# Latent attention, two MLPs and a state-space mixer over 256 tokens

A Trainium2 kernel in Tile, and a series of changes to it. Each change is traced through the code, then its result is given.

The kernel runs 256 tokens through latent attention, an MLP, a state-space layer and a second MLP, with weights streamed by `Flow` and split into high and low halves for the matmuls. In the attention part the loop over eight two-head units interleaves projections, transposes, scores, softmax and output products. `Banks` deals eight one-slot PSUM pools in rotation: `hold` takes two pools out of the rotation for an accumulator, and `release` puts them back after the last reader has been written in the code. `manual_schedule` keeps the PE instructions in code order, while Tile orders the other engines by data dependencies and slot releases. A tile therefore gets its bank only when every access to the previous tile of that bank is done.

## The inputs

The reference program's inputs, by name, type and shape:

~~~text
x: float32 [1, 256, 2048]
positions: int32 [1, 256]
mix_norm_g: float32 [2, 2048]
mlp_norm_g: float32 [2, 2048]
mlp_w_in: float32 [2, 2048, 8192]
mlp_w_out: float32 [2, 8192, 2048]
mla_w_in: float32 [1, 2048, 1088]
mla_q_norm_g: float32 [1, 512]
mla_w_uq: float32 [1, 512, 3072]
mla_kv_norm_g: float32 [1, 512]
mla_w_ukv: float32 [1, 512, 4096]
mla_qk_norm_q: float32 [1, 192]
mla_qk_norm_k: float32 [1, 192]
mla_w_o: float32 [1, 2048, 2048]
ssm_w_in: float32 [1, 2048, 10304]
ssm_conv_w: float32 [1, 4, 6144]
ssm_conv_b: float32 [1, 6144]
ssm_dt_bias: float32 [1, 64]
ssm_a_log: float32 [1, 64]
ssm_d: float32 [1, 64]
ssm_norm_g: float32 [1, 4096]
ssm_w_out: float32 [1, 4096, 2048]
~~~

## The kernel

This version passes the check below. Parts that the changes do not touch are left out, as marked.

~~~python
import math
from contextlib import ExitStack
import numpy as np
import concourse.bacc as bacc
import concourse.bass as bass
import concourse.tile as tile
from concourse import bass_utils, mybir
F32 = mybir.dt.float32
F32R = mybir.dt.float32r
I32 = mybir.dt.int32
AF = mybir.ActivationFunctionType
ALU = mybir.AluOpType
AX = mybir.AxisListType
PSUM = bass.MemoryType.PSUM
P = 128
S = 256
D = 2048
FF = 8192
EPS = 1e-6
HEADS = 16
UNITS = 8
HD = 192
GROUPS = 8
SCALE = HD ** -0.5
NEG = -1.0e30
LEAST = -3.0e38
MAGIC = 12582912.0
C_ID, C_G0, C_GQ, C_GK, C_MQ, C_TRI, C_SEL = 0, 128, 144, 336, 528, 656, 784
C_INV, C_DTB, C_ALOG, C_CW, C_CB, C_DSK, C_END = 848, 880, 944, 1008, 1200, 1248, 1312
# ... lines 30 to 40 left out
class Unit:
    def __init__(self, key, nk, n, loads, make):
        self.key, self.nk, self.n, self.loads, self.make = key, nk, n, loads, make
class Load:
    def __init__(self, pool, src):
        self.pool, self.src, self.tile = pool, src, None
class Flow:
    def __init__(self, nc, pools, seq, ahead):
        self.nc, self.pools, self.ahead = nc, pools, ahead
        self.units = [u for entry in seq for u in entry(self)]
        self.loaded, self.done, self.at = 0, 0, 0
        self.split = {}
    def fetch(self, ld, cuts=None, beside=None):
        n = ld.src.shape[-1]
        ld.tile = self.pools[ld.pool].tile([P, 1024], F32, tag=ld.pool, name=f"w{ld.pool}{self.loaded}")
# ... lines 56 to 59 left out
    def load(self, upto, cuts=None, beside=None):
        while self.loaded < min(upto, len(self.units)):
            for ld in self.units[self.loaded].loads:
                self.fetch(ld, cuts, beside)
            self.loaded += 1
    def halves(self, raw, n, step=None):
        nc = self.nc
        h = self.pools["wh"].tile([P, 1024], F32R, tag="wh", name=f"wh{self.done}")
        lo = self.pools["wl"].tile([P, 1024], F32R, tag="wl", name=f"wl{self.done}")
# ... lines 69 to 73 left out
    def narrow_halves(self, raw):
        nc = self.nc
        out = []
        for q, p in enumerate(("wh", "wl")):
            t = self.pools[p].tile([P, 1024], F32R, tag=p, name=f"{p}{self.done}")
# ... lines 79 to 89 left out
    def next(self, key):
# ... lines 91 to 94 left out
        self.at += 1
        return u, self.split.pop(j)
    def more(self, key):
        return self.at < len(self.units) and self.units[self.at].key == key
    def piece(self, key):
        while True:
            u, (h, lo) = self.next(key)
            n = u.nk * u.n
# ... lines 103 to 107 left out
def classical(key, src, nk=4, n=512):
    def units(flow):
# ... lines 110 to 113 left out
        for k in range(0, nk, 2):
            ld = Load("raw", src[:, k * n:(k + 2) * n])
            first = key == ("ain", "c", 0)
            out.append(Unit(key, 2, n, [ld], lambda ld=ld, f=first: flow.halves(ld.tile, 2 * n, 512 if f else None)))
        return out
    return units
def part(key, src):
    def units(flow):
        ld = Load("raw", src)
        return [Unit(key, 2, 512, [ld], lambda: flow.halves(ld.tile, 1024))]
    return units
def seven(layer, p, src):
    state = {}
    def quarter(d, i, j):
        return src[2 * i + d // 2, 2 * p + j][:, (d % 2) * 1024:(d % 2) * 1024 + 1024]
    def unit(flow, name, d):
# ... lines 130 to 133 left out
        def make():
            if name == "N7":
# ... lines 136 to 139 left out
                return out
            if name == "N5" and d not in LATE5:
                add("b12", "b11", "b12")
                return halves("b12")
# ... lines 144 to 149 left out
        def load(k, pool, q):
            st[k] = Load(pool, quarter(d, *q))
            return st[k]
        loads = {"M1": lambda: [load("b11", "rx", (0, 0))],
                 "N7": lambda: [load("b12", B12, (0, 1)), load("b22", "raw", (1, 1))],
                 "M2": lambda: [load("M2", "raw", (1, 0))], "N3": lambda: [load("N3", "raw", (1, 1))]}
        return Unit(("s", layer, p, name, d), 2, 512, loads.get(name, list)(), make)
    return unit
class Banks:
    name = "bank"
    def __init__(self, pools):
        self.free = list(pools)
    def tile(self, *a, **kw):
        self.free.append(self.free.pop(0))
        return self.free[-1].tile(*a, **kw)
    def hold(self, name):
        pools, self.free = self.free[:2], self.free[2:]
        return pools, [p.tile([P, 512], F32, tag=self.name, name=f"{name}{i}") for i, p in enumerate(pools)]
class Trunk:
    def __init__(self, tc, ctx, d, out):
        self.tc, self.nc, self.d, self.out = tc, tc.nc, d, out
        nc = self.nc
        pool = lambda name, bufs, **kw: ctx.enter_context(tc.tile_pool(name=name, bufs=bufs, **kw))
        self.c = pool("const", 1)
        self.st = pool("stat", 24)
        self.res = pool("res", 1)
        self.xtp = pool("xt", 8)
        self.k4 = pool("k4", 8)
        self.s2 = pool("s2", 8)
        self.gb = pool("gb", 2)
        self.wp = {"raw": pool("raw", 6), "wh": pool("wh", 4), "wl": pool("wl", 4)}
        self.queue, self.pump = [], None
        self.nsm = 0
        self.uid = 0
    def name(self, s):
        self.uid += 1
        return f"{s}_{self.uid}"
    def banks(self, ctx, *sizes):
        pools = [ctx.enter_context(self.tc.tile_pool(name=name, bufs=n, space=PSUM, reuse_waits="tile"))
                 for name, n in zip(("acc", "sm", "yp"), sizes)]
        self.acc, self.sm, self.yp = pools + pools[-1:] * (3 - len(pools))
    def ps(self, pool, name):
        return pool.tile([P, 512], F32, tag=pool.name, name=self.name(name))
    def later(self, n, fn):
        self.queue.append([n, fn])
    def tick(self):
        ready = []
# ... lines 197 to 204 left out
    def drain(self):
        while self.queue:
            self.tick()
    def stat(self, n):
        return self.st.tile([P, 16], F32, tag="st", name=self.name("st"))[:, :n]
    def scratch(self):
        return self.s2.tile([P, 512], F32, tag="s2", name=self.name("s2"))
    def acc_tile(self):
        return self.ps(self.acc, "acc")
    def bank(self, wide=True):
        if wide == "acc":
            return self.acc_tile()
        self.nsm += 1
        if wide and self.nsm % 2:
            return self.ps(self.yp, "yp")
        return self.ps(self.sm, "sm")
    def ktile(self, pool, dt=F32R):
        return pool.tile([P, 4, 256], dt, tag=pool.name, name=self.name(pool.name))
    def rsqrt(self, ssq, n, width, eps=EPS, scale=None):
# ... lines 224 to 229 left out
        return r
    def square_sum(self, src, acc, scale=1.0):
        n = src.shape[-1]
        junk = self.scratch()
        self.nc.scalar.activation(junk[:, :n], src, AF.Square, scale=scale, accum_out=acc)
    def split_out(self, h, lo, src):
        self.nc.scalar.activation(h, src, AF.Copy)
        self.nc.vector.tensor_tensor(lo, src, h.bitcast(F32), ALU.subtract)
    def transposes(self, src, h, lo, t, wide=True):
        sl = slice(t * P, (t + 1) * P)
        self.transposed(src, h[:, :, sl], lo[:, :, sl], wide)
    def transposed(self, src, h, lo, wide=True):
        b = self.bank(wide)
        for j in range(4):
            self.nc.tensor.transpose(b[:, j * P:(j + 1) * P], src[:, j * P:(j + 1) * P], self.ident)
        self.split_out(h, lo, b.rearrange("p (k n) -> p k n", k=4))
    def block(self, keys, lhs, n=512, accs=None, first=True, last=True, mid=()):
        nc = self.nc
        if accs is None:
            accs = [self.acc_tile() for _ in range(2)]
        kt = 0
        for ik, key in enumerate(keys):
            for nk, wh, wl, end in self.flow.piece(key):
                en = last and ik == len(keys) - 1 and end
                for q in range(nk):
                    for t in range(2):
                        ah, al = lhs(kt + q, t)
                        nc.tensor.matmul(accs[t][:, :n], ah, wh[:, q, :], start=first and kt + q == 0, stop=False)
                        nc.tensor.matmul(accs[t][:, :n], al, wh[:, q, :], start=False, stop=False)
                for q in range(nk):
                    for t in range(2):
                        nc.tensor.matmul(accs[t][:, :n], lhs(kt + q, t)[0], wl[:, q, :], start=False, stop=en and q == nk - 1)
                kt += nk
                if not end:
                    for fn in mid:
                        fn()
            self.tick()
        return accs
    def products(self, accs, key, lhs, kt, first, last):
        nc = self.nc
        u, (h, lo) = self.flow.next(key)
# ... lines 271 to 278 left out
    def narrow_block(self, key, tiles, then, lag=1):
# ... lines 280 to 295 left out
        self.tick()
    def from_tiles(self, tiles, off=0):
        def lhs(kt, t):
            h, lo = tiles[(kt + off) // 4]
            sl = slice(t * P, (t + 1) * P)
            return h[:, (kt + off) % 4, sl], lo[:, (kt + off) % 4, sl]
        return lhs
    def boundary_begin(self, gain, by_tile=False):
        self.nx = {} if by_tile else [None] * 4
        self.by_tile = by_tile
        self.nx_ssq = self.stat(8)
        self.nx_gain = gain
    def gain_tile(self, src):
        t = self.gb.tile([P, 512], F32, tag="gb", name=self.name("gb"))
        self.nc.sync.dma_start(t, src)
        return t
    def finalize(self, nb, accs, wide=True):
        nc = self.nc
        g = self.gain_tile(self.nx_gain[nb])
        if not self.by_tile:
            self.nx[nb] = (self.ktile(self.xtp), self.ktile(self.xtp))
        elif nb % 2 == 0:
            for t in range(2):
                self.nx[nb // 2, t] = [self.ktile(self.xtp).rearrange("p a b -> p (a b)").rearrange("p (k n) -> p k n", n=P)
                                       for _ in range(2)]
        for t in range(2):
            if self.by_tile:
                h, lo = (v[:, 4 * (nb % 2):4 * (nb % 2) + 4] for v in self.nx[nb // 2, t])
            else:
                h, lo = (v[:, :, t * P:(t + 1) * P] for v in self.nx[nb])
            x = self.x[t][nb]
            nc.vector.tensor_tensor(x, accs[t], x, ALU.add)
            xg = self.scratch()
            nc.vector.tensor_tensor(xg, x, g, ALU.mult)
            self.square_sum(x, self.nx_ssq[:, t * 4 + nb:t * 4 + nb + 1])
            self.later(0, lambda h=h, lo=lo, xg=xg: self.transposed(xg, h, lo, wide))
    def boundary_end(self):
        self.xT = self.nx
        self.set_rstd(self.nx_ssq)
# ... lines 335 to 344 left out
    def add_residual(self, nb, accs):
        for t in range(2):
            x = self.x[t][nb]
            self.nc.vector.tensor_tensor(x, accs[t], x, ALU.add)
    def start(self, seq):
        nc, d = self.nc, self.d
        self.flow = Flow(nc, self.wp, seq, (6, 3))
        cst = self.c.tile([P, C_END], F32, name="cst")
        self.cst = cst
        self.ident = cst[:, C_ID:C_ID + P]
        self.mhalf = self.c.tile([P, 16], F32, name="mhalf")
        warm = self.s2.tile([P, 512], F32R, tag="s2", name="warm")
        nc.vector.memset(warm.bitcast(F32), 1.0)
        bank = self.ps(self.sm, "warmed")
        for _ in range(WARM):
            nc.tensor.matmul(bank, warm[:, :P], warm, start=True, stop=True)
        nc.gpsimd.memset(self.mhalf, -0.5)
        nc.scalar.dma_start(cst[:, C_G0:C_GQ], d["cst"][:, C_G0:C_GQ])
        nc.scalar.activation(self.stat(1), self.mhalf[:, :1], AF.Copy)
        raws = [self.ktile(self.k4, F32) for _ in range(4)]
        parts = [(0, slice(k, k + 1)) for k in range(4)] + [(1, slice(0, 2)), (1, slice(2, 4)), (2, slice(0, 4)), (3, slice(0, 4))]
        def some_x():
            j, k = parts.pop(0)
            nc.sync.dma_start(raws[j][:, k], d["xT"][j][:, k])
        self.flow.load(2, ((0, 512), (512, 1024)), some_x)
        for u in range(3, 7):
            some_x()
            self.flow.load(u)
        self.pos = self.c.tile([P, 2], I32, name="pos")
        self.x = [[self.res.tile([P, 512], F32, name=f"x{t}{n}") for n in range(4)] for t in range(2)]
        self.rs_pool = [self.c.tile([P, 4], F32, name=f"rs{i}") for i in range(2)]
        self.phase = 0
        self.xT = [(self.ktile(self.xtp), self.ktile(self.xtp)) for _ in range(4)]
        def split_x(j, ks):
            h, lo = self.xT[j]
            for k in ks:
                g = cst[:, C_G0 + 4 * j + k:C_G0 + 4 * j + k + 1]
                if (j, k) == (0, 0):
                    nc.vector.tensor_scalar(h[:, k], raws[j][:, k], g, None, ALU.mult)
                else:
                    nc.scalar.activation(h[:, k], raws[j][:, k], AF.Copy, scale=g)
                nc.vector.scalar_tensor_tensor(lo[:, k], raws[j][:, k], g, h[:, k].bitcast(F32), ALU.mult, ALU.subtract)
        split_x(0, (0,))
        self.flow.convert(1)
        split_x(0, (1, 2))
        self.flow.convert(2)
        split_x(0, (3,))
        self.flow.load(7)
        nc.sync.dma_start(cst[:, :C_G0], d["cst"][:, :C_G0])
        nc.sync.dma_start(cst[:, C_GQ:], d["cst"][:, C_GQ:])
        nc.sync.dma_start(self.pos, d["pos"])
        split_x(1, range(4))
        ssq = self.stat(8)
        self.later(0, lambda: split_x(2, range(4)))
        self.later(1, lambda: split_x(3, range(4)))
        def stats(n):
            for t in range(2):
                nc.sync.dma_start(self.x[t][n], d["x"][t * P:(t + 1) * P, n * 512:(n + 1) * 512])
                self.square_sum(self.x[t][n], ssq[:, t * 4 + n:t * 4 + n + 1])
            if n == 3:
                self.set_rstd(ssq)
        for n, at in enumerate(X_AT):
            self.later(at, lambda n=n: stats(n))
    def mlp(self, layer, gain):
        with ExitStack() as ctx:
            self.banks(ctx, 4, 2, 2)
            mp = ctx.enter_context(self.tc.tile_pool(name="mlp", bufs=1, reuse_waits="tile"))
            for name, n in (("rx", 4), ("ry", 1)):
                self.flow.pools[name] = ctx.enter_context(self.tc.tile_pool(name=name, bufs=n, reuse_waits="tile"))
            self.flow.ahead = (4, 3)
            self.mlp_body(mp, layer, gain)
    def combinations(self, mp, xa):
        nc = self.nc
        f, S = {}, {}
        def whole(i, t):
            pool = "rx" if len(f) < 3 else "ry"
            f[i, t] = self.flow.pools[pool].tile([P, 1024], F32, tag=pool, name=self.name("xf"))
# ... lines 422 to 424 left out
        def put(name, src, pool):
            S[name] = [(self.ktile(self.xtp).rearrange("p a b -> p (a b)") if pool is None else
                        pool.tile([P, 1024], F32R, name=self.name("s" + name))).rearrange("p (k n) -> p k n", n=P)
                       for _ in range(2)]
            self.split_out(*[v.rearrange("p k n -> p (k n)") for v in S[name]], src)
        def less(out, a, b):
            nc.vector.tensor_tensor(out, a, b, ALU.subtract)
            return out
# ... lines 433 to 443 left out
        def three():
            put("N3", f[1, 0], None)
        return S, (one, two, three)
    def mlp_body(self, mp, layer, gain):
# ... lines 448 to 456 left out
        def relu(src, t):
            r = self.scratch()
            nc.scalar.activation(r, src, AF.Relu, scale=rs[t])
            return r
        def lhs_x(kt, t):
            return [v[:, kt % 8] for v in xa[kt // 8, t]]
        def lhs_u(pp):
            return self.from_tiles([us[pp, 0], us[pp, 1]])
# ... lines 465 to 469 left out
        def when(us, fn):
            due.append((at[0] + us, fn))
# ... lines 472 to 476 left out
        def turn(r, p, j, t, us):
            fn = hidden(r, p, j, t)
            at[1] = max(at[0] + us, at[1] + TR_GAP)
            due.append((at[1], lambda: fn(False)))
        def pair_of_banks(pool):
            return [pool.tile([P, 512], F32, tag=pool.name, name=self.name(pool.name)) for _ in range(2)]
        sub = lambda o, a, b: nc.vector.tensor_tensor(o, a, b, ALU.subtract)
        plus = lambda o, a, b: nc.vector.tensor_tensor(o, a, b, ALU.add)
        def relu_in_place(r, t):
            nc.scalar.activation(r, r, AF.Relu, scale=rs[t])
            return r
# ... lines 488 to 515 left out
        for tok in tokens:
            key = (tok[0], layer) + tok[1:]
            if tok[0] == "s":
# ... lines 519 to 522 left out
                if count.setdefault(name, 0) % 4 == 0:
                    pool = self.sm if name == "N7" else self.acc
                    bank[name] = pool.tile([P, 512], F32, tag=pool.name, name=self.name("st"))
# ... lines 526 to 567 left out
        if gain is not None:
            self.boundary_end()
    def result(self, t, nb, cols, acc):
        x = self.x[t][nb][:, cols]
        self.nc.vector.tensor_tensor(x, acc[:, cols], x, ALU.add)
        self.nc.sync.dma_start(self.out[t * P:(t + 1) * P, nb * 512 + cols.start:nb * 512 + cols.stop], x)
    def last_block(self, keys, lhs):
        units = [(wh, wl) for key in keys for nk, wh, wl, end in self.flow.piece(key)]
        for t, cols in ((0, slice(0, 512)), (1, slice(0, 256)), (1, slice(256, 512))):
            acc = self.acc_tile()
            for i, (wh, wl) in enumerate(units):
                for q in range(2):
                    ah, al = lhs(2 * i + q, t)
                    for a, w in ((ah, wh), (al, wh), (ah, wl)):
                        self.nc.tensor.matmul(acc[:, cols], a, w[:, q, cols], start=i + q == 0 and w is wh and a is ah,
                                              stop=i == len(units) - 1 and q == 1 and w is wl)
            self.result(t, 3, cols, acc)
    def rope_tables(self, mp):
        nc = self.nc
        self.cc = mp.tile([P, 4, 64], F32, name="cc")
        self.ss = mp.tile([P, 4, 64], F32, name="ss")
        posf = self.stat(2)
        nc.vector.tensor_copy(posf, self.pos)
        ang = mp.tile([P, 2, 2, 32], F32, name="ang")
        inv = self.cst[:, C_INV:C_INV + 32]
        raw = mp.tile([P, 2, 32], F32, name="angr")
        for t in range(2):
            nc.vector.tensor_scalar(raw[:, t], inv, posf[:, t:t + 1], None, ALU.mult)
        hi = mp.tile([P, 2, 32], F32R, name="angh")
# ... lines 597 to 600 left out
        tot = mp.tile([P, 128], F32, name="angs")
        pr = mp.tile([P, 128], F32, name="angp")
        rd = mp.tile([P, 128], F32, name="angq")
        def fraction(v, c=MAGIC):
            nc.vector.tensor_scalar(rd, v, c, c, ALU.add, ALU.subtract)
            nc.vector.tensor_tensor(v, v, rd, ALU.subtract)
        parts = inv_two_pi_parts()
        nc.vector.tensor_scalar(tot, a2, parts[4], None, ALU.mult)
        nc.vector.tensor_scalar(pr, a2, parts[3], None, ALU.mult)
        nc.vector.tensor_tensor(tot, tot, pr, ALU.add)
        for i in (2, 1, 0):
            nc.vector.tensor_scalar(pr, a2, parts[i], None, ALU.mult)
            if i == 0:
                fraction(pr, 2 * MAGIC)
# ... lines 615 to 623 left out
    def rope_trig(self, mp, f, pr):
        nc = self.nc
        sn = pr[:, 0:64]
        cs = pr[:, 64:128]
        with self.tc.issue_after(self.flow.last.ins):
            nc.scalar.activation(sn, f, AF.Sin, scale=2 * math.pi)
            nc.scalar.activation(cs, f, AF.Sin, scale=math.pi)
# ... lines 631 to 635 left out
            cv = self.cc.rearrange("p (t h) f -> p t h f", t=2)[:, :, h, :]
            sv = self.ss.rearrange("p (t h) f -> p t h f", t=2)[:, :, h, :]
            nc.gpsimd.tensor_copy(cv[:, :, 0:32], cs3)
            nc.gpsimd.tensor_copy(cv[:, :, 32:64], cs3)
            nc.gpsimd.tensor_copy(sv[:, :, 32:64], sn3)
            nc.gpsimd.tensor_scalar(sv[:, :, 0:32], sn3, -1.0, None, ALU.mult)
    def rope(self, mp, x):
        nc = self.nc
        m = x.shape[2]
        cc, ss = (v.rearrange("p (t h) f -> p t h f", t=2)[:, :, 0:m] for v in (self.cc, self.ss))
        a = mp.tile([P, 4, 64], F32, tag="ropea", name=self.name("ra"), bufs=1).rearrange("p (t h) f -> p t h f", t=2)[:, :, 0:m]
        b = mp.tile([P, 4, 64], F32, tag="ropeb", name=self.name("rb"), bufs=1).rearrange("p (t h) f -> p t h f", t=2)[:, :, 0:m]
        nc.gpsimd.tensor_tensor(a, x, cc, ALU.mult)
        nc.gpsimd.tensor_tensor(b[:, :, :, 0:32], x[:, :, :, 32:64], ss[:, :, :, 0:32], ALU.mult)
        nc.gpsimd.tensor_tensor(b[:, :, :, 32:64], x[:, :, :, 0:32], ss[:, :, :, 32:64], ALU.mult)
        nc.gpsimd.tensor_tensor(x, a, b, ALU.add)
    def latent(self, accs, gain, tiles):
# ... lines 653 to 661 left out
        for t in range(2):
            cn = self.scratch()
            nc.vector.scalar_tensor_tensor(cn, accs[t], r2[:, t:t + 1], g, ALU.mult, ALU.mult)
            fns.append(lambda t=t, cn=cn: self.transposes(cn, tiles[0], tiles[1], t))
        return fns
    def mla(self, gain):
        nc, d = self.nc, self.d
        with ExitStack() as ctx:
            mp = ctx.enter_context(self.tc.tile_pool(name="mla", bufs=1, reuse_waits="tile"))
            self.mla_body(mp, gain)
    def mla_body(self, mp, gain):
        nc, d = self.nc, self.d
        cq = [mp.tile([P, 4, 256], F32R, name=f"cq{i}") for i in range(2)]
        ckv = [mp.tile([P, 4, 256], F32R, name=f"ckv{i}") for i in range(2)]
        mask = mp.tile([P, 384], F32, name="mask")
        def setup():
            nc.gpsimd.memset(mask[:, P:256], 0.0)
            for o in (0, 256):
                nc.scalar.activation(mask[:, o:o + P], self.cst[:, C_MQ:C_MQ + P], AF.Copy)
            self.rope_tables(mp)
        self.later(2, setup)
        xT = self.from_tiles(self.xT)
        accs = self.block([("ain", "c", q) for q in range(4)], xT)
        for fn in self.latent(accs, d["kvg"], ckv):
            self.later(3, fn)
        accs = self.block([("ain", "q", q) for q in range(4)], xT)
        lat = self.latent(accs, d["qg"], cq)
        kro = mp.tile([P, 2, 64], F32, name="kro")
        krss = mp.tile([P, 4], F32, name="krss")
        kraw = mp.tile([P, 2, 64], F32, name="kraw")
# ... lines 692 to 698 left out
        self.narrow_block(("ain", "r", 0), self.xT, k_rope)
        gq = self.cst[:, C_GQ:C_GQ + HD]
        gk = self.cst[:, C_GK:C_GK + HD]
        cqT, ckvT = self.from_tiles([cq]), self.from_tiles([ckv])
        oT = [(self.ktile(self.k4), self.ktile(self.k4)) for _ in range(4)]
        U = [dict() for _ in range(UNITS)]
        def hold(u, name):
            U[u][name + "b"], accs = self.acc.hold(self.name(name))
            return accs
        def release(u, name):
            self.acc.free += U[u].pop(name + "b")
        def s0q(u):
            U[u]["q"] = self.block([("uq", u)], cqT, n=384, accs=hold(u, "q"))
        def q_stats(u):
            accs = U[u]["q"]
            ssq = self.stat(4)
            for t in range(2):
                for h in range(2):
                    self.square_sum(accs[t][:, h * HD:(h + 1) * HD], ssq[:, 2 * t + h:2 * t + h + 1])
            U[u]["qr"] = self.rsqrt(ssq, 4, HD)
        def q_norm(u):
            accs, r = U[u]["q"], U[u]["qr"]
            qn = mp.tile([P, 2, 2 * HD], F32, tag="qn", name=f"qn{u}", bufs=2)
            for turned in (True, False):
                for t in range(2):
                    for h in range(2):
                        o, i, n = (256 + h * 64, P, 64) if turned else (h * P, 0, P)
                        nc.vector.scalar_tensor_tensor(qn[:, t, o:o + n], accs[t][:, h * HD + i:h * HD + i + n],
                                                       r[:, 2 * t + h:2 * t + h + 1], gq[:, i:i + n], ALU.mult, ALU.mult)
                if turned:
                    self.rope(mp, qn[:, :, 256:384].rearrange("p t (h f) -> p t h f", h=2))
            U[u]["qn"] = qn
            release(u, "q")
        def s0kv(u, mid=()):
            accs = self.block([("ukv", u)], ckvT, accs=hold(u, "kv"), mid=mid)
            v = mp.tile([P, 2, 2, P], F32, tag="v", name=f"v{u}", bufs=3)
            ssq, tot = self.stat(4), self.stat(4)
            for t in range(2):
                for h in range(2):
                    self.square_sum(accs[t][:, h * P:(h + 1) * P], ssq[:, 2 * t + h:2 * t + h + 1], scale=HD ** -0.5)
            nc.gpsimd.tensor_tensor(tot, ssq, krss, ALU.add)
            for t in range(2):
                nc.scalar.activation(v[:, t].rearrange("p h f -> p (h f)"), accs[t][:, 256:512], AF.Copy)
            U[u]["kv"], U[u]["kr"], U[u]["v"] = accs, self.rsqrt(tot, 4, 0), v
        def k_norm(u):
            accs, r = U[u]["kv"], U[u]["kr"]
            kn = mp.tile([P, 2, 2 * HD], F32, tag="kn", name=f"kn{u}", bufs=2)
            for t in range(2):
                for h in range(2):
                    rc = r[:, 2 * t + h:2 * t + h + 1]
                    nc.vector.scalar_tensor_tensor(kn[:, t, h * P:(h + 1) * P], accs[t][:, h * P:(h + 1) * P], rc, gk[:, 0:P],
                                                   ALU.mult, ALU.mult)
                    nc.scalar.activation(kn[:, t, 256 + h * 64:320 + h * 64], kro[:, t], AF.Copy, scale=rc)
            U[u]["kn"] = kn
            release(u, "kv")
        def s1(u, name):
            src = U[u][name + "n"]
            dst = self.ktile(self.xtp, F32)
            for i in range(2):
                b = self.bank()
                parts = 2 - i
                for j in range(parts):
                    for t in range(2):
                        o = j * 256 + t * P
                        k = (2 * i + j) * P
                        nc.tensor.transpose(b[:, o:o + P], src[:, t, k:k + P], self.ident)
                v = b[:, :parts * 256].rearrange("p (k n) -> p k n", k=parts)
                if (i == 0) == (name == "q"):
                    nc.vector.tensor_copy(dst[:, 2 * i:2 * i + parts], v)
                else:
                    nc.scalar.activation(dst[:, 2 * i:2 * i + parts], v, AF.Copy)
            U[u][name + "T"] = dst
        def s2(u):
            qT, kT = U[u]["qT"], U[u]["kT"]
            p = self.ktile(self.xtp, F32).rearrange("p a b -> p (a b)")
            mx, nm, sm, rc = self.stat(4), self.stat(4), self.stat(4), self.stat(4)
            spans = ((0, P), (P, 384))
            parts = ((0, P), (P, 256))
            bs = [self.bank() for h in range(2)]
            for h in range(2):
                for o, n in parts:
                    nc.tensor.matmul(bs[h][:, o:o + n], qT[:, h, o:o + P], kT[:, h, :n], start=o == 0, stop=False,
                                     skip_group_check=o > 0)
            for o, n in parts:
                for h in range(2):
                    r = slice(64 * h, 64 * h + 64)
                    nc.tensor.matmul(bs[h][:, o:o + n], qT[r, 2, o:o + P], kT[r, 2, :n], start=False, stop=True,
                                     skip_group_check=o > 0)
            for h in range(2):
                b = bs[h]
                for i, (a, z) in enumerate(spans):
                    j = 2 * h + i
                    nc.vector.tensor_tensor_reduce(p[:, h * 384 + a:h * 384 + z], b[:, a:z], mask[:, a:z], 1.0, LEAST,
                                                   ALU.add, ALU.max, mx[:, j:j + 1])
                U[u]["nm"] = nc.vector.tensor_scalar(nm[:, 2 * h:2 * h + 2], mx[:, 2 * h:2 * h + 2], -SCALE, None, ALU.mult)
                for i, (a, z) in enumerate(spans):
                    j = 2 * h + i
                    v = p[:, h * 384 + a:h * 384 + z]
                    nc.scalar.activation(v, v, AF.Exp, bias=nm[:, j:j + 1], scale=SCALE, accum_out=sm[:, j:j + 1])
                nc.vector.reciprocal(rc[:, 2 * h:2 * h + 2], sm[:, 2 * h:2 * h + 2])
                for i, (a, z) in enumerate(spans):
                    j = 2 * h + i
                    nc.vector.tensor_scalar(p[:, h * 384 + a:h * 384 + z], p[:, h * 384 + a:h * 384 + z], rc[:, j:j + 1],
                                            None, ALU.mult)
            U[u]["p"] = p
        def s3(u):
            p = U[u]["p"]
            pT = self.ktile(self.xtp, F32).rearrange("p a b -> p (a b)")
            for h in range(2):
                b = self.bank()
                for i in range(3):
                    nc.tensor.transpose(b[:, i * P:(i + 1) * P], p[:, h * 384 + i * P:h * 384 + (i + 1) * P], self.ident)
                if h == 0:
                    nc.vector.tensor_copy(pT[:, 0:384], b[:, 0:384])
                else:
                    nc.scalar.activation(pT[:, 384:768], b[:, 0:384], AF.Copy)
            U[u]["pT"] = pT
        def s4(u):
            pT, v = U[u]["pT"], U[u]["v"]
            b = self.bank()
            for h in range(2):
                o = h * 256
                nc.tensor.matmul(b[:, o:o + 256], v[:, 0, h], pT[:, h * 384:h * 384 + 256], start=True, stop=False)
                nc.tensor.matmul(b[:, o + P:o + 256], v[:, 1, h], pT[:, h * 384 + 256:h * 384 + 384], start=False, stop=True)
            h, lo = oT[u // 2]
            k = (u % 2) * 2
            self.split_out(h[:, k:k + 2], lo[:, k:k + 2], b.rearrange("p (k n) -> p k n", k=2))
        lhs = self.from_tiles(oT)
        wo = lambda nb, qs: [("wo", q, nb) for q in qs]
        def wob(nb, q, accs, first=False):
            return self.block(wo(nb, [q]), self.from_tiles(oT, 4 * q), accs=accs, first=first, last=q == 3)
        s0kv(0, lat)
        self.rope(mp, kro.unsqueeze(2))
        s0q(0)
        q_stats(0)
        k_norm(0)
        s0q(1)
        q_norm(0)
        q_stats(1)
        s1(0, "k")
        s0kv(1)
        q_norm(1)
        k_norm(1)
        a0 = a1 = None
        for u in range(UNITS):
            s1(u, "q")
            if u:
                s1(u, "k")
            if u + 2 < UNITS:
                s0q(u + 2)
                q_stats(u + 2)
            elif u == UNITS - 2:
                a0 = wob(0, 0, hold(u, "a"), True)
            else:
                wob(0, 2, a0)
            if u:
                s4(u - 1)
            s2(u)
            if u + 2 < UNITS:
                with self.tc.issue_after(U[u]["nm"].ins):
                    q_norm(u + 2)
                s0kv(u + 2)
            elif u == UNITS - 2:
                wob(0, 1, a0)
            else:
                self.boundary_begin(gain, True)
                a1 = wob(1, 0, hold(u, "a"), True)
            s3(u)
            if u + 2 < UNITS:
                k_norm(u + 2)
        wob(1, 1, a1)
        s4(UNITS - 1)
        wob(1, 2, a1)
        wob(0, 3, a0)
        self.finalize(0, a0)
        release(UNITS - 2, "a")
        wob(1, 3, a1)
        self.finalize(1, a1)
        release(UNITS - 1, "a")
        for nb in (2, 3):
            self.finalize(nb, self.block(wo(nb, range(4)), lhs))
        self.boundary_end()
    def ssm(self, gain):
        with ExitStack() as ctx:
            self.banks(ctx, 4, 4)
            sp = ctx.enter_context(self.tc.tile_pool(name="ssm", bufs=1, reuse_waits="tile"))
            dp = ctx.enter_context(self.tc.tile_pool(name="cum", bufs=1, space=bass.MemoryType.DRAM))
            self.ssm_body(sp, dp, gain)
    def ssm_body(self, sp, dp, gain):
        nc, d, cst = self.nc, self.d, self.cst
        lhs_x = self.from_tiles(self.xT)
        xT, rs = self.xT, self.rs
        dt = sp.tile([P, 2, 64], F32, name="dt")
        cumT = sp.tile([P, 2, 64], F32, name="cumT")
        edge = sp.tile([P, 2, 64], F32, name="edge")
        cumD = dp.tile([32, 2 * S], F32, name="cumD")
        cb, fm, xg, xd, yT, ws = {}, {}, {}, {}, {}, {}
        ready, gated = set(), set()
        cm, decayed, brought, asked, last, turn_of = {}, {}, {}, set(), [-99.0], [0]
        at, due = [0.0, 0.0], []
        count = [0]
        def when(us, fn):
            count[0] += 1
            due.append((at[0] + us, count[0], fn))
        def small(us, fn, gap=2.6):
            at[1] = max(at[0] + us, at[1] + gap)
            when(at[1] - at[0], fn)
        def move(us):
            at[0] += us
            while due and min(due)[0] <= at[0]:
                e = min(due)
                due.remove(e)
# ... lines 911 to 914 left out
        def evac(accs):
            ev = []
            for t in range(2):
                e = self.scratch()
                nc.scalar.activation(e, accs[t], AF.Copy, scale=rs[t])
                ev.append(e)
            return ev
        def conv(ev, ct, dst, after, lag=8):
            def half(j):
                b = self.ps(self.sm, "sm")
                for k in range(2):
                    for t in range(2):
# ... lines 927 to 930 left out
                for k in range(2):
# ... lines 932 to 935 left out
                    for i in (2, 1, 0):
                        m = 3 - i
                        nc.vector.scalar_tensor_tensor(o[:, m:256], v[:, 0:256 - m], wc(i), o[:, m:256], ALU.mult, ALU.add)
                nc.scalar.activation(dst(j, a), a, AF.Silu)
                if j:
                    after()
# ... lines 942 to 946 left out
            def after():
                if ("B", i) in fm and ("C", i) in fm and name == "C":
                    for g in range(4 * i, 4 * i + 4):
                        small(7, lambda g=g: cb_group(g))
            conv(evac(accs), (32 if name == "B" else 40) + 4 * i,
                 lambda j, a: t[:, 2 * j:2 * j + 2].rearrange("p a b -> p (a b)"), after, 8)
        def cb_group(g):
            B, C = fm["B", g // 4][:, g % 4], fm["C", g // 4][:, g % 4]
# ... lines 955 to 958 left out
            t = sp.tile([P, 3, P], F32, name=f"cb{g}")
# ... lines 960 to 1032 left out
        def x_done(g, accs):
            fmx = [None, None]
            ev = evac(accs)
            xg[g], xd[g] = [None, None], [None, None]
            def dst(j, a):
                fmx[j] = a
                return a
            def back(t):
# ... lines 1041 to 1045 left out
                x = sp.tile([P, 512], F32, tag="xtm", name=f"xtm{g}_{t}", bufs=XTM)
                nc.scalar.activation(x, b, AF.Copy)
                w = sp.tile([P, 512], F32, tag="xd", name=f"xd{g}_{t}", bufs=XD)
# ... lines 1049 to 1065 left out
            def after():
                small(10, lambda: back(0))
                small(10, lambda: back(1))
            conv(ev, 4 * g, dst, after)
        def decay_begin(g):
            if g >= GROUPS:
                return
            cm[g] = sp.tile([P, 8, 2, P], F32, tag="cm", name=f"cm{g}", bufs=2)
# ... lines 1074 to 1186 left out
def yT_of(yT, i):
    return [yT[2 * i], yT[2 * i + 1]]
XTM, XD = 6, 4
# ... lines 1190 to 1202 left out
X_AT = (1, 2, 3, 3)
SSM_ORDER = ["B0", "dt0", "C0", "x0", "x1", "B1", "C1", "z0", "z1", "x2", "x3", "o0", "z2", "z3", "x4", "x5", "o1",
             "z4", "z5", "x6", "x7", "o201", "z6", "z7", "o223"]
B12 = "raw"
WARM = 7
LATE5 = ()
TR = (10, 8, 7, 7, 5)
TR_GAP = 4
PAUSE = 2.7
def merged(p, blocks):
# ... lines 1213 to 1229 left out
    while main or late or second or units:
# ... lines 1231 to 1238 left out
        else:
            if op is None:
                op = late or second
            n, d = op.pop(0)
            out.append(("s", p, n, d))
            t, work = t + 1.36, work + (1.22 if n == "N5" and d in LATE5 else vector.get(n, 2.44))
            done[n, d] = t
            if n in ("N5", "N6") and d == 3 and {("N5", 3), ("N6", 3)} <= set(done):
                work += 2.73
            elif d == 3 and n in ("N4", "M2", "N3"):
                work += 0.68
    return out
def plan():
    out = [("c", 0, 0, o) for o in range(8)]
    for p in range(1, 8):
        first = [(("o", p - 2, 3), 4)] if p > 1 else [(("c", 0, 1), 8)]
        out += merged(p, first + [(("o", p - 1, nb), 4) for nb in range(4 if p == 7 else 3)])
    return out
def sequence(d):
    seq = []
    add = lambda *a: seq.append(classical(*a))
    for j, name in ((1, "c"), (0, "q")):
        for q in range(4):
            add(("ain", name, q), d["ain"][q, j])
    add(("ain", "r", 0), d["ainr"], 16, 64)
    uq = lambda u: add(("uq", u), d["uq"][u], 4, 384)
    ukv = lambda u: add(("ukv", u), d["ukv"][u])
    wo = lambda nb, qs: [add(("wo", q, nb), d["wo"][q, nb]) for q in qs]
    ukv(0)
    uq(0), uq(1)
    ukv(1)
    for u in range(2, UNITS):
        uq(u)
        ukv(u)
    wo(0, (0, 1, 2)), wo(1, (0, 1, 2))
    wo(0, (3,)), wo(1, (3,))
    wo(2, range(4)), wo(3, range(4))
    def mlp(i):
        mi, mo = d[f"mi{i}"], d[f"mo{i}"]
        unit = [seven(i, p, mi) for p in range(8)]
        for tok in plan():
            if tok[0] == "s":
                seq.append(lambda flow, t=tok: [unit[t[1]](flow, *t[2:])])
            else:
                kind, p, j, o = tok
                src = mi[o // 2, 2 * p + j] if kind == "c" else mo[2 * p + o // 2, j]
                seq.append(part((kind, i) + tok[1:], src[:, (o % 2) * 1024:(o % 2) * 1024 + 1024]))
        for nb in range(4):
            for q in range(2):
                add(("mo", i, 7, nb, q), mo[14 + q, nb])
    mlp(0)
    col = lambda name, i: {"z": 0, "x": 8, "B": 16, "C": 18}[name] + i
    so = lambda k, nb: add(("so", k, nb), d["so"][k, nb])
    for tok in ssm_plan():
        if tok[0] == "dt":
            add(("si", "dt", 0, 0), d["sidt"], 16, 64)
        else:
            kind, name, i, o = tok
            src = d["so"][2 * name + o // 2, i] if kind == "o" else d["si"][o // 2, col(name, i)]
            seq.append(part((("so",) if kind == "o" else ("si",)) + (name, i, o), src[:, (o % 2) * 1024:(o % 2) * 1024 + 1024]))
    for pair in ((0, 1), (2, 3)):
        for k in (6, 7):
            for nb in pair:
                so(k, nb)
    mlp(1)
    return seq
def trunk(tc, d, out):
    with ExitStack() as ctx:
        ctx.enter_context(tc.manual_schedule(engines={mybir.EngineType.PE}))
        k = Trunk(tc, ctx, d, out)
        with ExitStack() as front:
            bk = [front.enter_context(tc.tile_pool(name=f"bank{i}", bufs=1, space=PSUM, reuse_waits="tile")) for i in range(8)]
            k.acc = k.sm = k.yp = Banks(bk)
            k.start(sequence(d))
            k.mla(d["g"][0])
        k.mlp(0, d["g"][1])
        k.ssm(d["g"][2])
        k.mlp(1, None)
        k.drain()
def pieces(w, n=512):
    K, N = w.shape
    return np.ascontiguousarray(w.reshape(K // 512, 4, P, N // n, n).transpose(0, 3, 2, 1, 4)).reshape(K // 512, N // n, P, 4 * n)
def narrow(w):
    return np.ascontiguousarray(w.reshape(16, P, 64).transpose(1, 0, 2)).reshape(P, 1024)
def rows(v, n):
    return np.ascontiguousarray(np.broadcast_to(v.reshape(-1, 1, n), (v.size // n, P, n)))
def kernel(x, positions, mix_norm_g, mlp_norm_g, mlp_w_in, mlp_w_out,
# ... lines 1326 to 1337 left out
    a["ainr"] = narrow(mi[:, 1024:])
    a["uq"] = pieces(f(mla_w_uq)[0], 384)[0]
    kv = f(mla_w_ukv)[0].reshape(512, UNITS, 2, 2, P).transpose(0, 1, 3, 2, 4).reshape(512, 4096)
    a["ukv"] = pieces(kv)[0]
    a["wo"] = pieces(f(mla_w_o)[0])
    for i in range(2):
        a[f"mi{i}"] = pieces(f(mlp_w_in)[i])
# ... lines 1345 to 1362 left out
    assert a["cst"].shape[1] == C_END
    nc = bacc.Bacc("TRN2", target_bir_lowering=False, num_devices=1, dynamic_dma_scratch_size=4096)
    d = {k: nc.dram_tensor(k, v.shape, I32 if k == "pos" else F32, kind="ExternalInput").ap() for k, v in a.items()}
    out = nc.dram_tensor("out", (S, D), F32, kind="ExternalOutput").ap()
    with tile.TileContext(nc) as tc:
        trunk(tc, d, out)
    res = bass_utils.run_bass_kernel_spmd(nc, [a], core_ids=[0])
    return res.results[0]["out"].reshape(1, S, D)
~~~

## The check

Each version is built for the chip and then run in the instruction-level simulator with its race detector on. The run must end, and the outputs must be finite and agree with the reference within bounds. A version can fail by a data race (a PSUM bank conflict among them), a semaphore race, a deadlock, NaN or inf, wrong values, a read of memory that it has not written, or a refusal by the build. The simulator fills memory that was never written with NaN and refuses most reads of bytes that still belong to an earlier tile. Tile gives a tile its slot at its first write; tiles of one tag take their slots in the order in which the code first writes them, while other ready work may be reordered; a deadlock over slots is found when the kernel is built.

## Change 1, to the kernel above

~~~diff
--- before.py
+++ after.py
@@ -155,16 +155,13 @@
                  "M2": lambda: [load("M2", "raw", (1, 0))], "N3": lambda: [load("N3", "raw", (1, 1))]}
         return Unit(("s", layer, p, name, d), 2, 512, loads.get(name, list)(), make)
     return unit
-class Banks:
+class Ring:
     name = "bank"
     def __init__(self, pools):
-        self.free = list(pools)
+        self.pools, self.n = pools, 0
     def tile(self, *a, **kw):
-        self.free.append(self.free.pop(0))
-        return self.free[-1].tile(*a, **kw)
-    def hold(self, name):
-        pools, self.free = self.free[:2], self.free[2:]
-        return pools, [p.tile([P, 512], F32, tag=self.name, name=f"{name}{i}") for i, p in enumerate(pools)]
+        self.n += 1
+        return self.pools[(self.n - 1) % len(self.pools)].tile(*a, **kw)
 class Trunk:
     def __init__(self, tc, ctx, d, out):
         self.tc, self.nc, self.d, self.out = tc, tc.nc, d, out
@@ -702,13 +699,8 @@
         cqT, ckvT = self.from_tiles([cq]), self.from_tiles([ckv])
         oT = [(self.ktile(self.k4), self.ktile(self.k4)) for _ in range(4)]
         U = [dict() for _ in range(UNITS)]
-        def hold(u, name):
-            U[u][name + "b"], accs = self.acc.hold(self.name(name))
-            return accs
-        def release(u, name):
-            self.acc.free += U[u].pop(name + "b")
         def s0q(u):
-            U[u]["q"] = self.block([("uq", u)], cqT, n=384, accs=hold(u, "q"))
+            U[u]["q"] = self.block([("uq", u)], cqT, n=384)
         def q_stats(u):
             accs = U[u]["q"]
             ssq = self.stat(4)
@@ -728,9 +720,8 @@
                 if turned:
                     self.rope(mp, qn[:, :, 256:384].rearrange("p t (h f) -> p t h f", h=2))
             U[u]["qn"] = qn
-            release(u, "q")
         def s0kv(u, mid=()):
-            accs = self.block([("ukv", u)], ckvT, accs=hold(u, "kv"), mid=mid)
+            accs = self.block([("ukv", u)], ckvT, mid=mid)
             v = mp.tile([P, 2, 2, P], F32, tag="v", name=f"v{u}", bufs=3)
             ssq, tot = self.stat(4), self.stat(4)
             for t in range(2):
@@ -750,7 +741,6 @@
                                                    ALU.mult, ALU.mult)
                     nc.scalar.activation(kn[:, t, 256 + h * 64:320 + h * 64], kro[:, t], AF.Copy, scale=rc)
             U[u]["kn"] = kn
-            release(u, "kv")
         def s1(u, name):
             src = U[u][name + "n"]
             dst = self.ktile(self.xtp, F32)
@@ -823,10 +813,11 @@
             h, lo = oT[u // 2]
             k = (u % 2) * 2
             self.split_out(h[:, k:k + 2], lo[:, k:k + 2], b.rearrange("p (k n) -> p k n", k=2))
+            U[u].clear()
         lhs = self.from_tiles(oT)
         wo = lambda nb, qs: [("wo", q, nb) for q in qs]
-        def wob(nb, q, accs, first=False):
-            return self.block(wo(nb, [q]), self.from_tiles(oT, 4 * q), accs=accs, first=first, last=q == 3)
+        def wob(nb, q, accs=None):
+            return self.block(wo(nb, [q]), self.from_tiles(oT, 4 * q), accs=accs, first=q == 0, last=q == 3)
         s0kv(0, lat)
         self.rope(mp, kro.unsqueeze(2))
         s0q(0)
@@ -835,20 +826,20 @@
         s0q(1)
         q_norm(0)
         q_stats(1)
-        s1(0, "k")
         s0kv(1)
         q_norm(1)
         k_norm(1)
         a0 = a1 = None
         for u in range(UNITS):
             s1(u, "q")
-            if u:
-                s1(u, "k")
+            s1(u, "k")
+            if u == 0:
+                pass
             if u + 2 < UNITS:
                 s0q(u + 2)
                 q_stats(u + 2)
             elif u == UNITS - 2:
-                a0 = wob(0, 0, hold(u, "a"), True)
+                a0 = wob(0, 0)
             else:
                 wob(0, 2, a0)
             if u:
@@ -862,7 +853,7 @@
                 wob(0, 1, a0)
             else:
                 self.boundary_begin(gain, True)
-                a1 = wob(1, 0, hold(u, "a"), True)
+                a1 = wob(1, 0)
             s3(u)
             if u + 2 < UNITS:
                 k_norm(u + 2)
@@ -871,10 +862,8 @@
         wob(1, 2, a1)
         wob(0, 3, a0)
         self.finalize(0, a0)
-        release(UNITS - 2, "a")
         wob(1, 3, a1)
         self.finalize(1, a1)
-        release(UNITS - 1, "a")
         for nb in (2, 3):
             self.finalize(nb, self.block(wo(nb, range(4)), lhs))
         self.boundary_end()
@@ -1307,8 +1296,8 @@
         ctx.enter_context(tc.manual_schedule(engines={mybir.EngineType.PE}))
         k = Trunk(tc, ctx, d, out)
         with ExitStack() as front:
-            bk = [front.enter_context(tc.tile_pool(name=f"bank{i}", bufs=1, space=PSUM, reuse_waits="tile")) for i in range(8)]
-            k.acc = k.sm = k.yp = Banks(bk)
+            ring = Ring([front.enter_context(tc.tile_pool(name=f"bank{i}", bufs=1, space=PSUM, reuse_waits="tile")) for i in range(8)])
+            k.acc = k.sm = k.yp = ring
             k.start(sequence(d))
             k.mla(d["g"][0])
         k.mlp(0, d["g"][1])
~~~

The change replaces `Banks`, with its `hold` and `release`, by a `Ring` that deals the eight PSUM banks in fixed rotation, and moves `s1(0, "k")` into the loop. Two things are to be checked: whether each `q` and `kv` accumulator is read out before PE must write its bank again, and whether no tile drawn before `finalize` needs a bank that `a0` or `a1` still occupies.

For `u > 0`, `s0q(u + 2)` draws two banks, `s4(u - 1)` one, `s2(u)` two, `s0kv(u + 2)` two and `s3(u)` two. The eighth draw after the first `q` bank is the second one of `s3(u)`. `q_norm(u + 2)` stands before it, and the PE work it waits for, up to `s0q(u + 2)` and, by `issue_after`, `s2(u)`, is all ahead on PE. The `kv` pair comes round at the next iteration's accumulators, after `k_norm(u + 2)`. These accumulators are read out in time.

`a0` is drawn at `u == 6`; number its draws 0 and 1. `s4(5)` takes 2, `s2(6)` 3 and 4, `wob(0, 1, a0)` none, `s3(6)` 5 and 6, and `s1(7, "q")` 7 and 8. Draw 8 is the bank of `a0[0]`, whose pool has `bufs=1`.

The transpose into it waits for the add in `finalize(0, a0)`. That add needs `wob(0, 2, a0)` and `wob(0, 3, a0)`, which `manual_schedule` keeps behind the waiting transpose. PE waits for a slot that only its own later matmuls can free.

Verdict: it deadlocks.

Result: the version deadlocked.

~~~text
DeadlockException: Deadlock detected!
Tile gb_392_2842 (needed by I-2843, InstDMACopy from kernel.py::307) is waiting for a slot of tag 'gb' of pool 'gb' (bufs=2); all of that tag's slots are held by gb_372_2604, gb_383_2670.
Tile wh57_2385 (needed by I-2387, InstActivation from kernel.py::71) is waiting for a slot of tag 'wh' of pool 'wh' (bufs=4); all of that tag's slots are held by wh53_2242, wh54_2298, wh55_2316, wh56_2367.
Tile sm_353_2350 (needed by I-2351, InstMatmult from kernel.py::754) is waiting for a slot of tag 'bank' of pool 'bank4' (bufs=1); all of that tag's slots are held by acc_338_2220.
Tile wraw63_2489 (needed by I-2490, InstDMACopy from kernel.py::59) is waiting for a slot of tag 'raw' of pool 'raw' (bufs=6); all of that tag's slots are held by wraw57_2296, wraw58_2314, wraw59_2365, wraw60_2383, wraw61_2442, wraw62_2460.
[cut]
~~~

## Change 2, to the kernel above

~~~diff
--- before.py
+++ after.py
@@ -155,16 +155,17 @@
                  "M2": lambda: [load("M2", "raw", (1, 0))], "N3": lambda: [load("N3", "raw", (1, 1))]}
         return Unit(("s", layer, p, name, d), 2, 512, loads.get(name, list)(), make)
     return unit
-class Banks:
+class Ring:
     name = "bank"
     def __init__(self, pools):
-        self.free = list(pools)
+        self.pools, self.n, self.kept = pools, 0, []
     def tile(self, *a, **kw):
-        self.free.append(self.free.pop(0))
-        return self.free[-1].tile(*a, **kw)
-    def hold(self, name):
-        pools, self.free = self.free[:2], self.free[2:]
-        return pools, [p.tile([P, 512], F32, tag=self.name, name=f"{name}{i}") for i, p in enumerate(pools)]
+        while self.n % len(self.pools) in self.kept:
+            self.n += 1
+        self.n += 1
+        return self.pools[(self.n - 1) % len(self.pools)].tile(*a, **kw)
+    def keep(self):
+        self.kept += [(self.n - i) % len(self.pools) for i in (1, 2)]
 class Trunk:
     def __init__(self, tc, ctx, d, out):
         self.tc, self.nc, self.d, self.out = tc, tc.nc, d, out
@@ -702,13 +703,8 @@
         cqT, ckvT = self.from_tiles([cq]), self.from_tiles([ckv])
         oT = [(self.ktile(self.k4), self.ktile(self.k4)) for _ in range(4)]
         U = [dict() for _ in range(UNITS)]
-        def hold(u, name):
-            U[u][name + "b"], accs = self.acc.hold(self.name(name))
-            return accs
-        def release(u, name):
-            self.acc.free += U[u].pop(name + "b")
         def s0q(u):
-            U[u]["q"] = self.block([("uq", u)], cqT, n=384, accs=hold(u, "q"))
+            U[u]["q"] = self.block([("uq", u)], cqT, n=384)
         def q_stats(u):
             accs = U[u]["q"]
             ssq = self.stat(4)
@@ -728,9 +724,8 @@
                 if turned:
                     self.rope(mp, qn[:, :, 256:384].rearrange("p t (h f) -> p t h f", h=2))
             U[u]["qn"] = qn
-            release(u, "q")
         def s0kv(u, mid=()):
-            accs = self.block([("ukv", u)], ckvT, accs=hold(u, "kv"), mid=mid)
+            accs = self.block([("ukv", u)], ckvT, mid=mid)
             v = mp.tile([P, 2, 2, P], F32, tag="v", name=f"v{u}", bufs=3)
             ssq, tot = self.stat(4), self.stat(4)
             for t in range(2):
@@ -750,7 +745,6 @@
                                                    ALU.mult, ALU.mult)
                     nc.scalar.activation(kn[:, t, 256 + h * 64:320 + h * 64], kro[:, t], AF.Copy, scale=rc)
             U[u]["kn"] = kn
-            release(u, "kv")
         def s1(u, name):
             src = U[u][name + "n"]
             dst = self.ktile(self.xtp, F32)
@@ -823,10 +817,11 @@
             h, lo = oT[u // 2]
             k = (u % 2) * 2
             self.split_out(h[:, k:k + 2], lo[:, k:k + 2], b.rearrange("p (k n) -> p k n", k=2))
+            U[u].clear()
         lhs = self.from_tiles(oT)
         wo = lambda nb, qs: [("wo", q, nb) for q in qs]
-        def wob(nb, q, accs, first=False):
-            return self.block(wo(nb, [q]), self.from_tiles(oT, 4 * q), accs=accs, first=first, last=q == 3)
+        def wob(nb, q, accs=None):
+            return self.block(wo(nb, [q]), self.from_tiles(oT, 4 * q), accs=accs, first=q == 0, last=q == 3)
         s0kv(0, lat)
         self.rope(mp, kro.unsqueeze(2))
         s0q(0)
@@ -835,20 +830,21 @@
         s0q(1)
         q_norm(0)
         q_stats(1)
-        s1(0, "k")
         s0kv(1)
         q_norm(1)
         k_norm(1)
         a0 = a1 = None
         for u in range(UNITS):
             s1(u, "q")
-            if u:
-                s1(u, "k")
+            s1(u, "k")
+            if u == 0:
+                self.acc.n += 4
             if u + 2 < UNITS:
                 s0q(u + 2)
                 q_stats(u + 2)
             elif u == UNITS - 2:
-                a0 = wob(0, 0, hold(u, "a"), True)
+                a0 = wob(0, 0)
+                self.acc.keep()
             else:
                 wob(0, 2, a0)
             if u:
@@ -862,7 +858,8 @@
                 wob(0, 1, a0)
             else:
                 self.boundary_begin(gain, True)
-                a1 = wob(1, 0, hold(u, "a"), True)
+                a1 = wob(1, 0)
+                self.acc.keep()
             s3(u)
             if u + 2 < UNITS:
                 k_norm(u + 2)
@@ -871,10 +868,10 @@
         wob(1, 2, a1)
         wob(0, 3, a0)
         self.finalize(0, a0)
-        release(UNITS - 2, "a")
+        del self.acc.kept[:2]
         wob(1, 3, a1)
         self.finalize(1, a1)
-        release(UNITS - 1, "a")
+        self.acc.kept.clear()
         for nb in (2, 3):
             self.finalize(nb, self.block(wo(nb, range(4)), lhs))
         self.boundary_end()
@@ -1307,8 +1304,8 @@
         ctx.enter_context(tc.manual_schedule(engines={mybir.EngineType.PE}))
         k = Trunk(tc, ctx, d, out)
         with ExitStack() as front:
-            bk = [front.enter_context(tc.tile_pool(name=f"bank{i}", bufs=1, space=PSUM, reuse_waits="tile")) for i in range(8)]
-            k.acc = k.sm = k.yp = Banks(bk)
+            ring = Ring([front.enter_context(tc.tile_pool(name=f"bank{i}", bufs=1, space=PSUM, reuse_waits="tile")) for i in range(8)])
+            k.acc = k.sm = k.yp = ring
             k.start(sequence(d))
             k.mla(d["g"][0])
         k.mlp(0, d["g"][1])
~~~

The change replaces the free list of `Banks` by a rotating `Ring` that skips the banks listed in `kept`, and advances `n` by four once at `u == 0`. Two things are to be checked: whether `keep()` records exactly the banks of `a0` and of `a1`, and whether every other bank is drawn again only where its previous tile's release needs no later PE instruction.

`tile` increments `n` and returns pool `(self.n - 1) % 8`, so after two adjacent draws `keep()` names exactly those banks. `block` draws both accumulators together. Call `a0`'s banks 0 and 1. `s4(5)` takes 2, `s2(6)` 3 and 4, `s3(6)` 5 and 6, `s1(7, "q")` 7 and, past the kept pair, 2. `s1(7, "k")` takes 3 and 4, `s4(6)` 5, `s2(7)` 6 and 7. `a1` skips 0 and 1 before its first draw and gets 2 and 3, adjacent, so the second record is exact too. `s3(7)` and `s4(7)` take 4, 5 and 6.

Each of those other tiles is emptied into SBUF by DVE or ACT without later PE work. At `u == 0` the jump puts unit 2's `q` on the banks of `s1(0, "q")`, `s2(0)` on those of `s1(0, "k")`, unit 2's `kv` on unit 1's `q`, and `s3(0)` on unit 1's `kv`, all with their readers already written in the code. From there a `q` or `kv` bank returns eight draws on, after `q_norm` or `k_norm`, which need no later PE instruction.

Verdict: it passes the check.

Result: the version passed the check.

## Change 3, on top of change 2

~~~diff
--- before.py
+++ after.py
@@ -155,17 +155,6 @@
                  "M2": lambda: [load("M2", "raw", (1, 0))], "N3": lambda: [load("N3", "raw", (1, 1))]}
         return Unit(("s", layer, p, name, d), 2, 512, loads.get(name, list)(), make)
     return unit
-class Ring:
-    name = "bank"
-    def __init__(self, pools):
-        self.pools, self.n, self.kept = pools, 0, []
-    def tile(self, *a, **kw):
-        while self.n % len(self.pools) in self.kept:
-            self.n += 1
-        self.n += 1
-        return self.pools[(self.n - 1) % len(self.pools)].tile(*a, **kw)
-    def keep(self):
-        self.kept += [(self.n - i) % len(self.pools) for i in (1, 2)]
 class Trunk:
     def __init__(self, tc, ctx, d, out):
         self.tc, self.nc, self.d, self.out = tc, tc.nc, d, out
@@ -640,7 +629,7 @@
             nc.gpsimd.tensor_copy(cv[:, :, 32:64], cs3)
             nc.gpsimd.tensor_copy(sv[:, :, 32:64], sn3)
             nc.gpsimd.tensor_scalar(sv[:, :, 0:32], sn3, -1.0, None, ALU.mult)
-    def rope(self, mp, x):
+    def rope(self, mp, x, eng=None):
         nc = self.nc
         m = x.shape[2]
         cc, ss = (v.rearrange("p (t h) f -> p t h f", t=2)[:, :, 0:m] for v in (self.cc, self.ss))
@@ -837,14 +826,11 @@
         for u in range(UNITS):
             s1(u, "q")
             s1(u, "k")
-            if u == 0:
-                self.acc.n += 4
             if u + 2 < UNITS:
                 s0q(u + 2)
                 q_stats(u + 2)
             elif u == UNITS - 2:
                 a0 = wob(0, 0)
-                self.acc.keep()
             else:
                 wob(0, 2, a0)
             if u:
@@ -859,7 +845,6 @@
             else:
                 self.boundary_begin(gain, True)
                 a1 = wob(1, 0)
-                self.acc.keep()
             s3(u)
             if u + 2 < UNITS:
                 k_norm(u + 2)
@@ -868,10 +853,8 @@
         wob(1, 2, a1)
         wob(0, 3, a0)
         self.finalize(0, a0)
-        del self.acc.kept[:2]
         wob(1, 3, a1)
         self.finalize(1, a1)
-        self.acc.kept.clear()
         for nb in (2, 3):
             self.finalize(nb, self.block(wo(nb, range(4)), lhs))
         self.boundary_end()
@@ -1304,8 +1287,7 @@
         ctx.enter_context(tc.manual_schedule(engines={mybir.EngineType.PE}))
         k = Trunk(tc, ctx, d, out)
         with ExitStack() as front:
-            ring = Ring([front.enter_context(tc.tile_pool(name=f"bank{i}", bufs=1, space=PSUM, reuse_waits="tile")) for i in range(8)])
-            k.acc = k.sm = k.yp = ring
+            k.banks(front, 8)
             k.start(sequence(d))
             k.mla(d["g"][0])
         k.mlp(0, d["g"][1])
~~~

The change removes `Ring` and its reservations, draws all PSUM tiles of the front from one eight-slot `acc` pool, and gives `rope` an unused argument. Two things are to be checked: whether the slots left beside `a0` and `a1` suffice for every tile first written before `finalize`, and whether each `q` and `kv` accumulator is released without work that PE has queued behind its slot.

`k.banks(front, 8)` zips one size, so `pools` holds one pool `acc` with eight slots, and `pools[-1:] * (3 - len(pools))` makes `sm` and `yp` the same pool. `ps` passes `tag=pool.name`, so every tile takes whichever of the eight slots is free. `a0` leaves six from `u == 6`, and `a1` leaves four. The other tiles up to `finalize(0, a0)` come from `s1`, `s2`, `s3` and `s4`. `s2` needs two at once for `bs`, the others one at a time, and DVE or ACT empties each into SBUF. Four slots suffice.

Between `s0q(u + 2)` and `q_norm(u + 2)`, PE writes one tile in `s4(u - 1)` and two in `s2(u)`; with the two of `q` that is five of eight. `issue_after` waits for `nm`, which needs no PE work after `s2(u)`. The `kv` pair is read by `square_sum`, the `v` copy and `k_norm(u + 2)`. Their `kn` and `v` slots were last read by `s1(u, "k")` and `s4(u - 1)`, both ahead on PE. Nothing queued behind is needed, and `eng` is never read.

Verdict: it passes the check.

Result: the version passed the check.

## Change 4, on top of change 3

~~~diff
--- before.py
+++ after.py
@@ -773,7 +773,7 @@
                     j = 2 * h + i
                     nc.vector.tensor_tensor_reduce(p[:, h * 384 + a:h * 384 + z], b[:, a:z], mask[:, a:z], 1.0, LEAST,
                                                    ALU.add, ALU.max, mx[:, j:j + 1])
-                U[u]["nm"] = nc.vector.tensor_scalar(nm[:, 2 * h:2 * h + 2], mx[:, 2 * h:2 * h + 2], -SCALE, None, ALU.mult)
+                nc.vector.tensor_scalar(nm[:, 2 * h:2 * h + 2], mx[:, 2 * h:2 * h + 2], -SCALE, None, ALU.mult)
                 for i, (a, z) in enumerate(spans):
                     j = 2 * h + i
                     v = p[:, h * 384 + a:h * 384 + z]
@@ -837,8 +837,7 @@
                 s4(u - 1)
             s2(u)
             if u + 2 < UNITS:
-                with self.tc.issue_after(U[u]["nm"].ins):
-                    q_norm(u + 2)
+                q_norm(u + 2)
                 s0kv(u + 2)
             elif u == UNITS - 2:
                 wob(0, 1, a0)
~~~

The change drops the `issue_after` edge that queued `q_norm(u + 2)` behind the `nm` instruction of `s2(u)`, and no longer stores that instruction. Two things are to be checked: whether the slots of `qn`, `ropea` and `ropeb` come free without work that waits behind `q_norm` on its engines, and whether data dependencies alone order `q_norm`'s reads of the `q` accumulators and of `qr`.

`q_norm(u + 2)` takes one tile of `qn` and, through `rope`, one each of `ropea` and `ropeb`. `qn` has `bufs=2`, so its slot was unit `u`'s, last read by the transposes of `s1(u, "q")`, which PE runs before `s0q(u + 2)`. `ropea` and `ropeb` have `bufs=1`; their earlier tiles are last read by `nc.gpsimd.tensor_tensor(x, a, b, ALU.add)` of the preceding `rope`, which waits for no PE work beyond that unit's own `q` accumulator. DVE may now take `q_norm(u + 2)` ahead of the reduces of `s2(u)`, but no slot it waits for depends on them.

The reads of `accs` follow the matmuls of `s0q(u + 2)`, and the reads of `qr` follow `rsqrt` on the sums that `square_sum` wrote. Both are read-after-write dependencies, tracked per tile and given semaphores. An accumulator's slot is released only after all its accessors. `issue_after` added a NoSync edge, which orders issue and protects no data. The removed `with` line held the only use of `U[u]["nm"]`, so no reader is left without its key.

Verdict: it passes the check.

Result: the version passed the check.

## Change 5, on top of change 3

~~~diff
--- before.py
+++ after.py
@@ -746,7 +746,11 @@
                         k = (2 * i + j) * P
                         nc.tensor.transpose(b[:, o:o + P], src[:, t, k:k + P], self.ident)
                 v = b[:, :parts * 256].rearrange("p (k n) -> p k n", k=parts)
-                if (i == 0) == (name == "q"):
+                if i and name == "q":
+                    for h in range(2):
+                        r = slice(64 * h, 64 * h + 64)
+                        nc.scalar.activation(dst[r, 2 + h], b[r, 0:256], AF.Copy)
+                elif (i == 0) == (name == "q"):
                     nc.vector.tensor_copy(dst[:, 2 * i:2 * i + parts], v)
                 else:
                     nc.scalar.activation(dst[:, 2 * i:2 * i + parts], v, AF.Copy)
@@ -756,19 +760,13 @@
             p = self.ktile(self.xtp, F32).rearrange("p a b -> p (a b)")
             mx, nm, sm, rc = self.stat(4), self.stat(4), self.stat(4), self.stat(4)
             spans = ((0, P), (P, 384))
-            parts = ((0, P), (P, 256))
-            bs = [self.bank() for h in range(2)]
             for h in range(2):
-                for o, n in parts:
-                    nc.tensor.matmul(bs[h][:, o:o + n], qT[:, h, o:o + P], kT[:, h, :n], start=o == 0, stop=False,
-                                     skip_group_check=o > 0)
-            for o, n in parts:
-                for h in range(2):
-                    r = slice(64 * h, 64 * h + 64)
-                    nc.tensor.matmul(bs[h][:, o:o + n], qT[r, 2, o:o + P], kT[r, 2, :n], start=False, stop=True,
-                                     skip_group_check=o > 0)
-            for h in range(2):
-                b = bs[h]
+                b = self.bank()
+                q0, q1 = qT[:, h], qT[:, 2 + h]
+                k0, k1 = kT[:, h], kT[:, 2]
+                for o, n in ((0, P), (P, 256)):
+                    nc.tensor.matmul(b[:, o:o + n], q0[:, o:o + P], k0[:, :n], start=True, stop=False)
+                    nc.tensor.matmul(b[:, o:o + n], q1[:, o:o + P], k1[:, :n], start=False, stop=True)
                 for i, (a, z) in enumerate(spans):
                     j = 2 * h + i
                     nc.vector.tensor_tensor_reduce(p[:, h * 384 + a:h * 384 + z], b[:, a:z], mask[:, a:z], 1.0, LEAST,
~~~

The change has `s1` copy each head's 64 turned query rows into its own plane of `dst`, and has `s2` contract that plane with `kT[:, 2]` over all 128 partitions. Two things are to be checked: whether the second span's `start=True` leaves the first span's finished scores in `b` intact, and whether every row of `qT[:, 2 + h]` that the matmul reads holds the value the product needs.

For each head and span, `s2` issues a matmul with `start=True` and one with `start=False, stop=True`. The first span's pair finishes columns 0 to 127 of `b` before the second span starts on columns 128 to 383. The Trainium skill, "PSUM — Partial Sum Buffer", states that the first matmul of a group clears the written bits of the whole bank on the quadrants it writes and leaves the data. No later matmul adds to columns 0 to 127, so those scores stay.

For `name == "q"` and `i == 1`, `s1` writes `dst[r, 2 + h]`: rows 0 to 63 of plane 2 and rows 64 to 127 of plane 3. No line writes the other 64 rows of either plane. `q1 = qT[:, 2 + h]` reads all 128 rows against `kT[:, 2]`, which holds both heads' turned keys, so those rows would have to be zero.

`dst` comes from `xtp`, whose eight slots `start` filled with the pairs of `self.xT`. In `s2(0)`, head 0, the `q1` matmul reads rows 64 to 127 of plane 2, bytes still belonging to an earlier `xt` tile. A chip would add stale values to the scores.

Verdict: it reads memory that it has not written, or goes out of bounds.

Result: the version read memory that it had not written, or went out of bounds.

~~~text
RuntimeError: Attempt to read data for sbuf tensor xt_111_984 (id: 220) accessed memory that's potentially conflicting with
  - xt_7_143 (line 212, 
~~~
